# A change to a kernel

A Trainium2 kernel in raw Bass for eight cores. Each change is traced through the code before it is run; then its result is given, and at the end why.

## The inputs

From the reference program:

~~~python
D_MODEL = 2048
BATCH = 1
SEQ = 256
DEPTH = 1
D_MIX = D_MODEL
D_CONV = D_MIX // 2
CONV_GROUPS = 16
CONV_WIDTH = 3
D_MLSTM = D_MIX - D_CONV
MLSTM_HEADS = 4
MLSTM_HEAD_DIM = D_MLSTM // MLSTM_HEADS
MLSTM_CHUNK = 64
N_KEYS = 128
N_EXPERTS = N_KEYS * N_KEYS
PEER_HEADS = 8
PEER_TOPK = 16
D_KEY = 256
PEER_BLOCK = 128
EPS = 1e-6
D_IN_PROJ = 3 * D_CONV + 4 * D_MLSTM + 2 * MLSTM_HEADS
kernel_name = "hymba_conv_mlstm_peer_layer"
_drawn_inputs = setup_inputs
def setup_inputs(seed: int = 0) -> dict:
    key = jax.random.key(seed)
    ks = jax.random.split(key, 16)
    f32 = jnp.float32
    nrm = lambda k, shape, s: jax.random.normal(k, shape, f32) * s
    x = jax.random.normal(ks[0], (BATCH, SEQ, D_MODEL), f32)
    norm_mix_g = 1.0 + nrm(ks[1], (DEPTH, D_MODEL), 0.02)
    w_in = nrm(ks[2], (DEPTH, D_MODEL, D_IN_PROJ), D_MODEL ** -0.5)
    b_igate = nrm(ks[3], (DEPTH, MLSTM_HEADS), 0.1)
    b_fgate = jnp.linspace(3.0, 6.0, MLSTM_HEADS, dtype=f32)[None, :] + nrm(ks[4], (DEPTH, MLSTM_HEADS), 0.1)
    conv_w = nrm(ks[5], (DEPTH, CONV_WIDTH, D_CONV), CONV_WIDTH ** -0.5)
    mlstm_norm_g = 1.0 + nrm(ks[6], (DEPTH, D_MLSTM), 0.02)
    w_out = nrm(ks[7], (DEPTH, D_MIX, D_MODEL), D_MIX ** -0.5)
    norm_ffn_g = 1.0 + nrm(ks[8], (DEPTH, D_MODEL), 0.02)
    w_query = nrm(ks[9], (DEPTH, D_MODEL, PEER_HEADS * D_KEY), D_MODEL ** -0.5)
    sub_keys_1 = nrm(ks[10], (DEPTH, N_KEYS, D_KEY // 2), (D_KEY // 2) ** -0.5)
    sub_keys_2 = nrm(ks[11], (DEPTH, N_KEYS, D_KEY // 2), (D_KEY // 2) ** -0.5)
    expert_u = nrm(ks[12], (DEPTH, N_EXPERTS, D_MODEL), D_MODEL ** -0.5)
    expert_v = nrm(ks[13], (DEPTH, N_EXPERTS, D_MODEL), PEER_HEADS ** -0.5)
    norm_final_g = 1.0 + nrm(ks[14], (D_MODEL,), 0.02)
    return {"x": x, "norm_mix_g": norm_mix_g, "w_in": w_in, "b_igate": b_igate,
            "b_fgate": b_fgate, "conv_w": conv_w, "mlstm_norm_g": mlstm_norm_g,
            "w_out": w_out, "norm_ffn_g": norm_ffn_g, "w_query": w_query,
            "sub_keys_1": sub_keys_1, "sub_keys_2": sub_keys_2, "expert_u": expert_u,
            "expert_v": expert_v, "norm_final_g": norm_final_g}
def setup_inputs(seed=0):
    import zlib
    import numpy as np
    out = dict(_drawn_inputs(seed))
    spreads = {}
    factors = {'b_igate': 200.0, 'mlstm_norm_g': 11.384, 'norm_final_g': 21.516, 'norm_ffn_g': 11.915}
    for name, (base, spread) in spreads.items():
        noise = np.random.default_rng([zlib.crc32(name.encode()), seed]).standard_normal(out[name].shape)
        drawn = base * np.exp(spread * noise) if base else spread * noise
        out[name] = __import__('jax').numpy.asarray(drawn.astype(out[name].dtype))
    for name, factor in factors.items():
        out[name] = (out[name] * factor).astype(out[name].dtype)
    return out
~~~

## The kernel

This version passes the check below. Parts that the changes do not touch are left out, as marked.

~~~python
from contextlib import ExitStack
import concourse.bass as bass
from concourse import mybir
ALU = mybir.AluOpType
ACT = mybir.ActivationFunctionType
AX_X = mybir.AxisListType.X
F32 = mybir.dt.float32
U32 = mybir.dt.uint32
P = 128
CORES = 8
EPS = 1e-6
LOWEST = -3.4028234663852886e38
FAR = 1e30
EXP_FLOOR = -200.0
T, D = 256, 2048
OWN = T // CORES
C = D // P
UC = C // 2
NH, DH = 4, 256
DC, DM = 1024, 1024
NK, DK = 128, 128
PH, TOPK = 8, 16
HALF = TOPK // 2
BLOCK = D // 4
UW = 2048
MATRICES = (("q", 8), ("k", 8), ("cx", 8), ("cc", 8), ("v", 8), ("cb", 8), ("o", 8), ("out", 16),
            ("query0", 8), ("query1", 8))
FIRST = {}
WEIGHT_TILES = 0
# ... lines 30 to 32 left out
SLOTS = 16
SMALL = {}
SMALL_W = 0
# ... lines 36 to 39 left out
def hybrid_layer(nc, x, small, gains, weights, expert_u, expert_v, out):
    with ExitStack() as ctx:
        def sb(name, shape, dt=F32):
            return ctx.enter_context(nc.sbuf_tensor(name, shape, dt))
        def sem(name):
            return ctx.enter_context(nc.semaphore(name))
# ... lines 46 to 50 left out
        G = work[:, 0:D]
        GT = work[:, D:2 * D].rearrange("p (k m) -> p k m", m=P)
# ... lines 53 to 60 left out
        same_token, iota16 = part("same_token"), place[:, 0:TOPK]
# ... lines 62 to 66 left out
        Z, E, LF, F_SUM, A, ONES, VALID = (rows[:, i, :] for i in range(7))
        SEEN_BIAS = rows[:, 3, :]
# ... lines 69 to 72 left out
        mixT = sb("mixT", [P, C, OWN])
        x1, xn2, u_nat = G[:, 0:BLOCK], G[:, BLOCK:2 * BLOCK], G[:, 3 * BLOCK:4 * BLOCK]
        xn2T = G[:, 2 * BLOCK:3 * BLOCK].rearrange("p (c m) -> p c m", m=P)
        mixer = work[:, D:2 * D].rearrange("p (i n) -> p i n", n=T)
# ... lines 77 to 82 left out
        X_SQ, X_MS, X_ROOT, X_INV, X_TMP = (col(2 * i, 2) for i in range(5))
        M_MAX, F_OWN, M_T, LIMIT, NQ, DEN = (col(10 + i) for i in range(6))
        SQ, MS, ROOT, INV, TMP, WARM, EPS_COL = (col(16 + i) for i in range(7))
        area = x_nat[:, :, :].rearrange("p a d -> p (a d)")
        taken = [0]
        def after_window(words):
            taken[0] += words
            assert taken[0] <= 2 * D
            return area[:, taken[0] - words:taken[0]]
# ... lines 92 to 98 left out
        idx_f = after_window(TOPK)
        gate, dots, acts = pairs(TOPK), pairs(TOPK), pairs(TOPK)
        total = after_window(2)
        spread = after_window(2 * TOPK * OWN).rearrange("p (g k t) -> p g k t", g=2, t=OWN)
        idx, v_idx = sb("idx", [P, 2, TOPK], U32), sb("v_idx", [P, 2, TOPK], U32)
        unused = after_window(TOPK)
        products = [xnT[:, i * UC:(i + 1) * UC, :].rearrange("p k t -> p (k t)") for i in range(2)]
        ps = ctx.enter_context(nc.psum_tensor("ps", [P, 8, 512], F32))
        flat = ps[:, :, :].rearrange("p b n -> p (b n)")
        chunks = flat.rearrange("p (k t) -> p k t", t=T)
        x_rep = flat[:, 0:D]
        gathered = [sem(f"gathered{s}") for s in range(SLOTS)]
        landed = [sem(f"landed{s}") for s in range(SLOTS)]
        x_landed = [sem(f"x_landed{a}") for a in range(2)]
        small_landed, gains_landed, out_stored = sem("small_landed"), sem("gains_landed"), sem("out_stored")
        constants, own_taken, own_copied = sem("constants"), sem("own_taken"), sem("own_copied")
        gains_spread, gains_copied = sem("gains_spread"), sem("gains_copied")
        tile_used, dotted, summed = sem("tile_used"), sem("dotted"), sem("summed")
        dve_step, warm = sem("dve_step"), sem("warm")
        x_squared, x_mean, x_root, x_inv, xs_dve, xs_act = (
            sem("x_squared"), sem("x_mean"), sem("x_root"), sem("x_inv"), sem("xs_dve"), sem("xs_act"))
        x_turned, xnT_dve, xnT_act = sem("x_turned"), sem("xnT_dve"), sem("xnT_act")
        gate_w_ready, gates_done, gate_act, gate_dve = (
            sem("gate_w_ready"), sem("gates_done"), sem("gate_act"), sem("gate_dve"))
        q_copied, q_turned, qT_ready = sem("q_copied"), sem("q_turned"), sem("qT_ready")
        G_copied, G_turned, GT_ready, S_done, sw_ready, sw_turned, swT_ready = (
            sem("G_copied"), sem("G_turned"), sem("GT_ready"), sem("S_done"), sem("sw_ready"),
            sem("sw_turned"), sem("swT_ready"))
        sx_done, sxT_ready, h_ready, h_squared, h_mean, h_root = (
            sem("sx_done"), sem("sxT_ready"), sem("h_ready"), sem("h_squared"), sem("h_mean"),
            sem("h_root"))
        cx_copied, u_ready, u_turned, uT_ready = (
            sem("cx_copied"), sem("u_ready"), sem("u_turned"), sem("uT_ready"))
        cb_copied, cb_turned, conv_ready = (
            sem("cb_copied"), sem("cb_turned"), sem("conv_ready"))
        o_ready, ml_ready, ml_turned, mix_ready = (
            sem("o_ready"), sem("ml_ready"), sem("ml_turned"), sem("mix_ready"))
        x1_ready, squared, sum_done, root_done, xn2_ready, xn2_turned, xn2T_ready, rep_done = (
            sem("x1_ready"), sem("squared"), sem("sum_done"), sem("root_done"),
            sem("xn2_ready"), sem("xn2_turned"), sem("xn2T_ready"), sem("rep_done"))
        s_done, s_copied, soft_in, soft_out, idx_ready, acts_ready, v_idx_ready, spread_ready = (
            sem("s_done"), sem("s_copied"), sem("soft_in"), sem("soft_out"), sem("idx_ready"), sem("acts_ready"),
            sem("v_idx_ready"), sem("spread_ready"))
        out_ready = sem("out_ready")
        def slot(n):
            return n % SLOTS
        def wait_landed(eng, n):
            if n < WEIGHT_TILES:
                eng.wait_ge(landed[slot(n)], 16 * (n // SLOTS + 1))
            else:
                eng.wait_ge(gathered[slot(n)], 16 * ((n - WEIGHT_TILES) // SLOTS + 1))
        def u_tile(g, k):
            return WEIGHT_TILES + TOPK * g + k
        def v_tile(g, k):
            return u_tile(g, k) + 2 * TOPK
        def last_of(name):
            return FIRST[name] + dict(MATRICES)[name]
        def free_slot(eng, n):
            before = n - SLOTS
            if before < 0:
                return
            if before < WEIGHT_TILES:
                eng.wait_ge(tile_used, before + 1)
                return
            m = before - WEIGHT_TILES
            if m < 2 * TOPK:
                eng.wait_ge(dotted, m + 1)
            else:
                eng.wait_ge(summed, m - 2 * TOPK + 1)
        with nc.Block() as block:
            @block.sync
            def _(sp):
                for a in range(2):
                    sp.dma_start(x_nat[:, a, :], x[a * P:(a + 1) * P, :]).then_inc(x_landed[a], 16)
                for n in range(WEIGHT_TILES):
                    free_slot(sp, n)
                    sp.dma_start(ring[:, slot(n), :], weights[n]).then_inc(landed[slot(n)], 16)
                sp.wait_ge(out_ready, 1)
                sp.dma_start(out, x1).then_inc(out_stored, 16)
                sp.wait_ge(out_stored, 16)
            @block.gpsimd
            def _(pool):
                pool.memset(ident, 0.0).then_inc(constants, 1)
                pool.iota(place[:, :], [[1, T]], base=0, channel_multiplier=0,
                          allow_small_or_imprecise_dtypes=True).then_inc(constants, 1)
                pool.wait_ge(constants, 2)
                pool.affine_select(out=ident, in_=ident, compare_op=ALU.not_equal, fill=1.0, base=0,
                                   pattern=[[-1, P]], channel_multiplier=1).then_inc(constants, 1)
                pool.wait_ge(small_landed, 16)
                for g in range(2):
                    src = part("gate_w").rearrange("p (k n) -> p k n", k=C)[:, :, g * NH:(g + 1) * NH]
                    nc.gpsimd.tensor_copy(gate_w[:, g, :, :].rearrange("p k (h t) -> p k h t", h=NH),
                                          src.unsqueeze(3).broadcast_to([P, C, NH, OWN])).then_inc(gate_w_ready, 1)
                for g in range(2):
                    for k in range(TOPK):
                        if k % HALF == 0:
                            pool.wait_ge(idx_ready, 2 * g + k // HALF + 1)
                        n = u_tile(g, k)
                        free_slot(pool, n)
                        pool.indirect_dma_start(
                            ring[:, slot(n), :], None, expert_u,
                            bass.IndirectOffsetOnAxis(ap=idx[:, g, k:k + 1], axis=0))\
                            .then_inc(gathered[slot(n)], 16)
                for g in range(2):
                    pool.wait_ge(v_idx_ready, g + 1)
                    for k in range(TOPK):
                        n = v_tile(g, k)
                        free_slot(pool, n)
                        pool.indirect_dma_start(
                            ring[:, slot(n), :], None, expert_v,
                            bass.IndirectOffsetOnAxis(ap=v_idx[:, g, k:k + 1], axis=0),
                            bounds_check=NK * NK - 1, oob_is_err=False).then_inc(gathered[slot(n)], 16)
            @block.tensor
            def _(pe):
                def weight_tile(n):
                    wait_landed(pe, n)
                    return ring[:, slot(n), :]
                def project(name, lhs, groups, bank):
                    rows_of, width = P // groups, 1024 // groups
                    for i in range(8):
                        w = weight_tile(FIRST[name] + i)
                        for kk in range(2):
                            k = 2 * i + kk
                            for g in range(groups):
                                last = nc.tensor.matmul(
                                    ps[g * rows_of:(g + 1) * rows_of, bank, 0:width], lhs(k, g),
                                    w[:, kk * 1024 + g * width:kk * 1024 + (g + 1) * width],
                                    start=k == 0, stop=k == C - 1)
                        last.then_inc(tile_used, 1)
                own = lambda k, g: xnT[:, k, T - OWN:T]
                own_and_before = lambda k, g: xnT[:, k, T - 64:T]
                pe.wait_ge(constants, 3)
                pe.wait_ge(x_landed[1], 16)
                for b in range(4):
                    last = nc.tensor.matmul(ps[b * OWN:(b + 1) * OWN, 7, :], ident[:, P - OWN:P],
                                            x_nat[:, 1, b * BLOCK:(b + 1) * BLOCK], start=True, stop=True)
                last.then_inc(own_taken, 1)
                pe.wait_ge(xs_dve, 1)
                pe.wait_ge(xs_act, 1)
                pe.wait_ge(own_copied, 1)
                for k in range(C):
                    for a in range(2):
                        last = nc.tensor.transpose(chunks[:, k, a * P:(a + 1) * P], x_nat[:, a, k * P:(k + 1) * P], ident)
                    if k % 2 == 1:
                        last.then_inc(x_turned, 1)
                pe.wait_ge(gate_w_ready, 2)
                for g in range(2):
                    for k in range(C):
                        if g == 0 and k % 2 == 0:
                            pe.wait_ge((xnT_dve, xnT_act)[k // 2 % 2], k // 4 * 2 + 2)
                        last = nc.tensor.matmul(ps[:, 0, g * T:(g + 1) * T], gate_w[:, g, k, :], xnT[:, k, :],
                                                start=k == 0, stop=k == C - 1)
                    last.then_inc(gates_done, 1)
                pe.wait_ge(gains_landed, 16)
                for i in range(2):
                    last = nc.tensor.matmul(ps[:, 2 + i, :], gain_rows[:, 2 * BLOCK:], gain_rows[:, i * BLOCK:(i + 1) * BLOCK],
                                            start=True, stop=True)
                last.then_inc(gains_spread, 1)
                project("q", own, NH, 1)
                pe.wait_ge(q_copied, 1)
                for c in range(2):
                    last = nc.tensor.transpose(ps[:, 1, T + c * P:T + (c + 1) * P], q_sb[:, c * P:(c + 1) * P], ident)
                last.then_inc(q_turned, 1)
                def turn_G(j):
                    pe.wait_ge(G_copied, j + 1)
                    if j >= 2:
                        pe.wait_ge(GT_ready, j - 1)
                    for c in range(4):
                        last = nc.tensor.transpose(ps[:, 2 + j % 2, c * P:(c + 1) * P],
                                                   G[:, j * BLOCK + c * P:j * BLOCK + (c + 1) * P], ident)
                    last.then_inc(G_turned, 1)
                pe.wait_ge(qT_ready, 1)
                pe.wait_ge(gains_copied, 2)
                for j in range(4):
                    for c in range(2):
                        w = weight_tile(FIRST["k"] + 2 * j + c)
                        for h in range(NH):
                            last = nc.tensor.matmul(ps[h * OWN:(h + 1) * OWN, 4 + j, :],
                                                    qT[:, c, h * OWN:(h + 1) * OWN],
                                                    w[:, h * BLOCK:(h + 1) * BLOCK], start=c == 0, stop=c == 1)
# ... lines 279 to 282 left out
                for k in range(C):
                    if k % 4 == 0:
                        pe.wait_ge(GT_ready, k // 4 + 1)
                    last = nc.tensor.matmul(ps[:, 1, 0:T], GT[:, k, :], xnT[:, k, :], start=k == 0, stop=k == C - 1)
                last.then_inc(S_done, 1)
                project("cx", own_and_before, 2, 2)
                project("cc", own_and_before, 2, 3)
                pe.wait_ge(sw_ready, 1)
                for a in range(2):
                    last = nc.tensor.transpose(ps[:, 1, T + a * P:T + (a + 1) * P], sw[:, a * P:(a + 1) * P], ident)
                last.then_inc(sw_turned, 1)
                pe.wait_ge(swT_ready, 1)
                for k in range(C):
                    for a in range(2):
                        last = nc.tensor.matmul(ps[:, 4 + k // 4, k % 4 * P:(k % 4 + 1) * P],
                                                x_nat[:, a, k * P:(k + 1) * P], swT[:, a, :],
                                                start=a == 0, stop=a == 1)
                    if k % 4 == 3:
                        last.then_inc(sx_done, 1)
                pe.wait_ge(u_ready, 1)
                for c in range(4):
                    last = nc.tensor.transpose(ps[:, 2, c * P:(c + 1) * P], u_nat[:, c * P:(c + 1) * P], ident)
                last.then_inc(u_turned, 1)
                pe.wait_ge(sxT_ready, 4)
                project("v", lambda k, h: sxT[:, k, h * OWN:(h + 1) * OWN], NH, 0)
                project("cb", own, NH, 1)
                project("o", own, NH, 3)
                pe.wait_ge(cb_copied, 1)
                for c in range(2):
                    last = nc.tensor.transpose(ps[:, 1, T + c * P:T + (c + 1) * P], cb_sb[:, c * P:(c + 1) * P], ident)
                last.then_inc(cb_turned, 1)
                pe.wait_ge(conv_ready, 1)
                for k in range(C):
                    if k == C // 2:
                        pe.wait_ge(ml_ready, 1)
                        for c in range(2):
                            last = nc.tensor.transpose(ps[:, 3, T + c * P:T + (c + 1) * P],
                                                       sig_o[:, c * P:(c + 1) * P], ident)
                        last.then_inc(ml_turned, 1)
                        pe.wait_ge(mix_ready, 1)
                    w = weight_tile(FIRST["out"] + k)
                    for b in range(4):
                        last = nc.tensor.matmul(ps[b * OWN:(b + 1) * OWN, 4, :], mixT[:, k, :],
                                                w[:, b * BLOCK:(b + 1) * BLOCK], start=k == 0, stop=k == C - 1)
                    last.then_inc(tile_used, 1)
                def sum_blocks(r):
                    pe.wait_ge(squared, r + 1)
                    nc.tensor.matmul(ps[:, 5, 0:1], same_token, SQ, start=True, stop=True).then_inc(sum_done, 1)
                sum_blocks(0)
                pe.wait_ge(xn2_ready, 1)
                for c in range(4):
                    last = nc.tensor.transpose(ps[:, 6, c * P:(c + 1) * P], xn2[:, c * P:(c + 1) * P], ident)
                last.then_inc(xn2_turned, 1)
                for b in range(4):
                    last = nc.tensor.matmul(ps[:, b, :], same_token[b * OWN:(b + 1) * OWN, :],
                                            xn2[b * OWN:(b + 1) * OWN, :], start=True, stop=True)
                last.then_inc(rep_done, 1)
                pe.wait_ge(xn2T_ready, 1)
                for g in range(2):
                    project(f"query{g}", lambda k, h: xn2T[:, k % 4, k // 4 * OWN:(k // 4 + 1) * OWN], NH, 4 + g)
                    pe.wait_ge(q_copied, g + 2)
                    for c in range(2):
                        last = nc.tensor.transpose(ps[:, 4 + g, T + c * P:T + (c + 1) * P],
                                                   q_sb[:, c * P:(c + 1) * P], ident)
                    last.then_inc(q_turned, 1)
                    pe.wait_ge(qT_ready, g + 2)
                    for s in range(2):
                        last = nc.tensor.matmul(ps[:, 7 - g, s * NK:(s + 1) * NK], qT[:, s, :], keys[:, s, :],
                                                start=True, stop=True)
                    last.then_inc(s_done, 1)
                nc.tensor.matmul(ps[:, 4, :], ident, x1, start=True, stop=False, skip_group_check=True)
                for g in range(2):
                    pe.wait_ge(spread_ready, g + 1)
                    for k in range(TOPK):
                        v = weight_tile(v_tile(g, k))
                        for b in range(4):
                            last = nc.tensor.matmul(ps[b * OWN:(b + 1) * OWN, 4, :], spread[:, g, k, :],
                                                    v[:, b * BLOCK:(b + 1) * BLOCK], start=False,
                                                    stop=g == 1 and k == TOPK - 1, skip_group_check=True)
                        last.then_inc(summed, 1)
                sum_blocks(1)
            @block.scalar
            def _(act):
                act.dma_start(smalls[:, :], small).then_inc(small_landed, 16)
                act.dma_start(gain_rows, gains).then_inc(gains_landed, 16)
                act.wait_ge(warm, 1)
                nc.scalar.activation(WARM, WARM, ACT.Sqrt).then_inc(warm, 1)
                for a in range(2):
                    act.wait_ge(x_landed[a], 16)
                    nc.scalar.activation(xnT[:, a * UC:(a + 1) * UC, :].rearrange("p k t -> p (k t)"), x_nat[:, a, :], ACT.Square,
                                         accum_out=X_SQ[:, a:a + 1]).then_inc(x_squared, 1)
                act.wait_ge(x_mean, 1)
                nc.scalar.activation(X_ROOT, X_MS, ACT.Sqrt).then_inc(x_root, 1)
                act.wait_ge(x_inv, 1)
                act.wait_ge(own_taken, 1)
                nc.scalar.activation(x_nat[:, 1, :], x_nat[:, 1, :], ACT.Copy, scale=X_INV[:, 1:2]).then_inc(xs_act, 1)
                act.wait_ge(small_landed, 16)
                for k in range(C):
                    if k // 2 % 2 == 1:
                        act.wait_ge(x_turned, k // 2 + 1)
                        nc.scalar.activation(xnT[:, k, :], chunks[:, k, :], ACT.Copy, scale=g_mix[:, k:k + 1])\
                            .then_inc(xnT_act, 1)
                act.wait_ge(gate_dve, 1)
                nc.scalar.activation(E, E, ACT.Exp, scale=-1.0).then_inc(gate_act, 1)
                act.wait_ge(gate_dve, 2)
                nc.scalar.activation(E, E, ACT.Ln).then_inc(gate_act, 1)
                act.wait_ge(gate_dve, 3)
                nc.scalar.activation(LIMIT, M_T, ACT.Exp, scale=-1.0).then_inc(gate_act, 1)
                nc.scalar.activation(E, A, ACT.Exp).then_inc(gate_act, 1)
                act.wait_ge(gains_spread, 1)
# ... lines 393 to 396 left out
                for j in range(4):
                    act.wait_ge(tile_used, FIRST["k"] + 2 * (j + 1))
                    nc.scalar.activation(G[:, j * BLOCK:(j + 1) * BLOCK], ps[:, 4 + j, :], ACT.Copy, scale=DH ** -0.5)\
                        .then_inc(G_copied, 1)
                act.wait_ge(sw_turned, 1)
# ... lines 402 to 404 left out
                nc.scalar.activation(u_nat, ps[:, 2, :], ACT.Copy).then_inc(cx_copied, 1)
                act.wait_ge(u_turned, 1)
                nc.scalar.activation(uT[:, :, :].rearrange("p (b c) t -> p c b t", b=2),
                                     ps[:, 2, :].rearrange("p (c b t) -> p c b t", c=4, b=2), ACT.Copy)\
                    .then_inc(uT_ready, 1)
                act.wait_ge(h_ready, 1)
                nc.scalar.activation(q_sb[:, :], h_sb, ACT.Square, accum_out=SQ).then_inc(h_squared, 1)
                act.wait_ge(h_mean, 1)
                nc.scalar.activation(ROOT, MS, ACT.Sqrt).then_inc(h_root, 1)
                act.wait_ge(tile_used, last_of("cb"))
                nc.scalar.activation(cb_sb, ps[:, 1, 0:T], ACT.Copy).then_inc(cb_copied, 1)
                act.wait_ge(tile_used, last_of("o"))
                nc.scalar.activation(sig_o, ps[:, 3, 0:DH], ACT.Sigmoid).then_inc(o_ready, 1)
                act.wait_ge(o_ready, 1)
                nc.scalar.activation(WARM, WARM, ACT.Sqrt)
                def root_of_mean(r):
                    act.wait_ge(sum_done, r + 1)
                    nc.scalar.activation(ROOT, ps[:, 5, 0:1], ACT.Sqrt, scale=1.0 / D, bias=EPS_COL).then_inc(root_done, 1)
                act.wait_ge(x1_ready, 1)
                nc.scalar.activation(xn2, x1, ACT.Square, accum_out=SQ).then_inc(squared, 1)
                root_of_mean(0)
                for g in range(2):
                    act.wait_ge(tile_used, last_of(f"query{g}"))
                    nc.scalar.activation(q_sb[:, :], ps[:, 4 + g, 0:T], ACT.Copy).then_inc(q_copied, 1)
                    act.wait_ge(s_done, g + 1)
                    nc.scalar.activation(scores[:, :, :].rearrange("p s n -> p (s n)"), ps[:, 7 - g, 0:2 * NK], ACT.Copy)\
                        .then_inc(s_copied, 1)
                    act.wait_ge(soft_in, g + 1)
                    nc.scalar.activation(gate[:, g, :], gate[:, g, :], ACT.Exp).then_inc(soft_out, 1)
                for g in range(2):
                    act.wait_ge(dotted, TOPK * (g + 1))
                    nc.scalar.activation(acts[:, g, :], dots[:, g, :], ACT.Gelu).then_inc(acts_ready, 1)
                nc.scalar.activation(WARM, WARM, ACT.Sqrt)
                act.wait_ge(summed, 2 * TOPK)
                nc.scalar.activation(xn2, ps[:, 4, :], ACT.Square, accum_out=SQ).then_inc(squared, 1)
                root_of_mean(1)
            @block.vector
            def _(dve):
                steps = [0]
                def chain(ins):
                    steps[0] += 1
                    ins.then_inc(dve_step, 1)
                    dve.wait_ge(dve_step, steps[0])
                def inverse_root(ms, root, inv, tmp):
                    chain(nc.vector.reciprocal(inv, root))
                    chain(nc.vector.scalar_tensor_tensor(out=tmp, in0=inv, scalar=-0.5, in1=inv, op0=ALU.mult, op1=ALU.mult))
                    chain(nc.vector.tensor_tensor(tmp, tmp, ms, ALU.mult))
                    chain(nc.vector.scalar_tensor_tensor(out=inv, in0=tmp, scalar=1.5, in1=inv, op0=ALU.add, op1=ALU.mult))
                nc.vector.memset(WARM, 1.0).then_inc(warm, 1)
                nc.vector.memset(EPS_COL, EPS)
                chain(nc.vector.memset(ONES, 1.0))
                dve.wait_ge(own_taken, 1)
                nc.vector.tensor_copy(x_own[:, :], ps[:, 7, :]).then_inc(own_copied, 1)
                dve.wait_ge(x_squared, 2)
                nc.vector.tensor_scalar(X_MS, X_SQ, 1.0 / D, EPS, ALU.mult, ALU.add).then_inc(x_mean, 1)
                dve.wait_ge(x_mean, 1)
                dve.wait_ge(x_root, 1)
# ... lines 462 to 475 left out
                dve.wait_ge(gates_done, 2)
                chain(nc.vector.tensor_scalar(Z, ps[:, 0, T:2 * T], part("b_f"), None, ALU.add))
                nc.vector.scalar_tensor_tensor(out=E, in0=Z, scalar=-1.0, in1=Z, op0=ALU.mult, op1=ALU.max)\
                    .then_inc(gate_dve, 1)
                chain(nc.vector.scalar_tensor_tensor(out=A, in0=ps[:, 0, 0:T], scalar=part("b_i"), in1=SEEN_BIAS,
                                                     op0=ALU.add, op1=ALU.add))
                dve.wait_ge(gate_act, 1)
                nc.vector.tensor_scalar(E, E, 1.0, None, ALU.add).then_inc(gate_dve, 1)
                dve.wait_ge(gate_act, 2)
                chain(nc.vector.scalar_tensor_tensor(out=LF, in0=Z, scalar=0.0, in1=E, op0=ALU.min, op1=ALU.subtract))
                chain(nc.vector.tensor_tensor(LF, LF, VALID, ALU.mult))
                chain(nc.vector.tensor_tensor_scan(F_SUM, ONES, LF, 0.0, ALU.mult, ALU.add))
                chain(nc.vector.tensor_tensor(A, A, F_SUM, ALU.subtract))
                chain(nc.vector.tensor_reduce(M_MAX, A, AX_X, ALU.max))
                chain(nc.vector.tensor_scalar(M_MAX, M_MAX, 0.0, None, ALU.max))
                chain(nc.vector.tensor_tensor(Z[:, 0:OWN], F_SUM[:, T - OWN:T], same_token[:, 0:OWN], ALU.mult))
                chain(nc.vector.tensor_reduce(F_OWN, Z[:, 0:OWN], AX_X, ALU.add))
                chain(nc.vector.tensor_tensor(M_T, F_OWN, M_MAX, ALU.add))
                nc.vector.tensor_scalar(A, A, M_MAX, EXP_FLOOR, ALU.subtract, ALU.max).then_inc(gate_dve, 1)
                dve.wait_ge(q_turned, 1)
# ... lines 496 to 503 left out
                dve.wait_ge(sw_ready, 1)
                chain(nc.vector.tensor_reduce(NQ, sw[:, :], AX_X, ALU.add))
                chain(nc.vector.scalar_tensor_tensor(out=DEN, in0=NQ, scalar=-1.0, in1=NQ, op0=ALU.mult, op1=ALU.max))
                chain(nc.vector.tensor_tensor(DEN, DEN, LIMIT, ALU.max))
# ... lines 508 to 516 left out
                def tap(w, dst):
                    return nc.vector.tensor_tensor(dst, uT[:, :, 30 + w:30 + w + OWN],
                                                   taps[:, w, :].unsqueeze(2).broadcast_to([P, 8, OWN]), ALU.mult)
                dve.wait_ge(uT_ready, 1)
                chain(tap(0, conv_y))
                for w in (1, 2):
                    chain(tap(w, conv_t))
                    chain(nc.vector.tensor_tensor(conv_y, conv_y, conv_t, ALU.add))
                dve.wait_ge(tile_used, last_of("v"))
                nc.vector.tensor_scalar(h_sb, ps[:, 0, 0:DH], DEN, None, ALU.mult).then_inc(h_ready, 1)
                dve.wait_ge(h_squared, 1)
                nc.vector.tensor_scalar(MS, SQ, 1.0 / DH, EPS, ALU.mult, ALU.add).then_inc(h_mean, 1)
                dve.wait_ge(h_mean, 1)
                dve.wait_ge(h_root, 1)
                inverse_root(MS, ROOT, INV, TMP)
                dve.wait_ge(cb_turned, 1)
                nc.vector.tensor_tensor(mixT[:, 0:8, :].rearrange("p (g c) t -> p g c t", c=2),
                                        ps[:, 1, T:2 * T].rearrange("p (c g t) -> p g c t", c=2, g=NH),
                                        conv_y.rearrange("p (g c) t -> p g c t", c=2), ALU.mult)\
                    .then_inc(conv_ready, 1)
                dve.wait_ge(o_ready, 1)
                nc.vector.scalar_tensor_tensor(out=sig_o, in0=h_sb, scalar=INV, in1=sig_o,
                                               op0=ALU.mult, op1=ALU.mult).then_inc(ml_ready, 1)
                dve.wait_ge(ml_turned, 1)
                nc.vector.tensor_tensor(mixT[:, 8:16, :].rearrange("p (h c) t -> p c h t", c=2),
                                        ps[:, 3, T:2 * T].rearrange("p (c h t) -> p c h t", c=2, h=NH),
                                        g_ml.unsqueeze(3).broadcast_to([P, 2, NH, OWN]), ALU.mult).then_inc(mix_ready, 1)
                def inverse_root_of_mean(r):
                    dve.wait_ge(root_done, r + 1)
                    chain(nc.vector.tensor_scalar(MS, ps[:, 5, 0:1], 1.0 / D, EPS, ALU.mult, ALU.add))
                    chain(nc.vector.reciprocal(INV, ROOT))
                    chain(nc.vector.scalar_tensor_tensor(out=TMP, in0=INV, scalar=MS, in1=INV, op0=ALU.mult, op1=ALU.mult))
                    chain(nc.vector.tensor_scalar(TMP, TMP, -0.5, 1.5, ALU.mult, ALU.add))
                dve.wait_ge(tile_used, last_of("out"))
                nc.vector.tensor_tensor(x1, ps[:, 4, :], x_own[:, :], ALU.add).then_inc(x1_ready, 1)
                dve.wait_ge(squared, 1)
                dve.wait_ge(gains_copied, 2)
                chain(nc.vector.tensor_tensor(xn2, x1, g_ffn[:, :], ALU.mult))
                inverse_root_of_mean(0)
                nc.vector.tensor_scalar(xn2, xn2, INV, TMP, ALU.mult, ALU.mult).then_inc(xn2_ready, 1)
                dve.wait_ge(xn2_turned, 1)
                nc.vector.tensor_copy(xn2T[:, :, :].rearrange("p c m -> p (c m)"), ps[:, 6, :]).then_inc(xn2T_ready, 1)
                def top8(groups):
                    for src, values, places, _ in groups:
                        last = nc.vector.max(values[:, 0:HALF], src)
                    chain(last)
                    for src, values, places, _ in groups:
                        last = nc.vector.max_index(places[:, 0:HALF], values[:, 0:HALF], src)
                    return last
                def next8(groups):
                    for src, values, _, spare in groups:
                        last = nc.vector.match_replace(spare, values[:, 0:HALF], src, LOWEST)
                    chain(last)
                    for _, values, _, spare in groups:
                        last = nc.vector.max(values[:, HALF:], spare)
                    chain(last)
                    for _, values, places, spare in groups:
                        last = nc.vector.max_index(places[:, HALF:], values[:, HALF:], spare)
                    return last
                def experts_of(g, i):
                    ks = slice(i * HALF, (i + 1) * HALF)
                    spots = [P, 2, HALF, TOPK]
                    nc.vector.tensor_scalar(half_i[:, 0, ks], best_i[:, ks], 4, None, ALU.logical_shift_right)
# ... lines 580 to 583 left out
                    chain(nc.vector.tensor_tensor(match[:, :, ks, :], match[:, :, ks, :],
                                                  top_f.unsqueeze(2).broadcast_to(spots), ALU.mult))
                    chain(nc.vector.tensor_reduce(found[:, :, ks], match[:, :, ks, :], AX_X, ALU.add))
                    chain(nc.vector.scalar_tensor_tensor(out=idx_f[:, ks], in0=found[:, 0, ks], scalar=float(NK),
                                                         in1=found[:, 1, ks], op0=ALU.mult, op1=ALU.add))
                    nc.vector.tensor_copy(idx[:, g, ks], idx_f[:, ks]).then_inc(idx_ready, 1)
                def query_turned(g):
                    dve.wait_ge(q_turned, g + 2)
                    nc.vector.tensor_copy(qT[:, :, :].rearrange("p c m -> p (c m)"), ps[:, 4 + g, T:2 * T])\
                        .then_inc(qT_ready, 1)
                def choose(g):
# ... lines 595 to 598 left out
                    chain(nc.vector.tensor_tensor(cand.rearrange("p (a b) -> p a b", b=TOPK),
                                                  top_v[:, 0, :].unsqueeze(2).broadcast_to([P, TOPK, TOPK]),
                                                  top_v[:, 1, :].unsqueeze(1).broadcast_to([P, TOPK, TOPK]), ALU.add))
                    nc.vector.tensor_copy(top_f, top_i)
                    by_pair = [(cand, best_v, best_i, left[:, 0, :])]
# ... lines 604 to 609 left out
                    dve.wait_ge(soft_out, g + 1)
                    chain(nc.vector.tensor_reduce(total[:, g:g + 1], gate[:, g, :], AX_X, ALU.add))
                    chain(nc.vector.reciprocal(total[:, g:g + 1], total[:, g:g + 1]))
                    chain(nc.vector.tensor_scalar(gate[:, g, :], gate[:, g, :], total[:, g:g + 1], None, ALU.mult))
                def dot(g, k):
                    n = u_tile(g, k)
                    done = TOPK * g + k
                    if done >= 2:
                        dve.wait_ge(dotted, done - 1)
                    wait_landed(dve, n)
                    u = ring[:, slot(n), :]
                    nc.vector.scalar_tensor_tensor(out=products[k % 2], in0=u, scalar=1.0, in1=x_rep, op0=ALU.mult, op1=ALU.mult,
                                                   accum_out=dots[:, g, k:k + 1]).then_inc(dotted, 1)
                def weigh(g):
                    dve.wait_ge(acts_ready, g + 1)
                    chain(nc.vector.tensor_tensor(acts[:, g, :], acts[:, g, :], gate[:, g, :], ALU.mult))
                    chain(nc.vector.tensor_scalar(unused, acts[:, g, :], 0.0, float(NK * NK), ALU.is_equal, ALU.mult))
                    nc.vector.tensor_tensor(v_idx[:, g, :], unused, idx[:, g, :], ALU.add).then_inc(v_idx_ready, 1)
                    nc.vector.tensor_tensor(spread[:, g, :, :], acts[:, g, :].unsqueeze(2).broadcast_to([P, TOPK, OWN]),
                                            same_token[:, 0:OWN].unsqueeze(1).broadcast_to([P, TOPK, OWN]), ALU.mult)\
                        .then_inc(spread_ready, 1)
                query_turned(0)
                choose(0)
                query_turned(1)
                choose(1)
                dve.wait_ge(rep_done, 1)
                for g in range(2):
                    for k in range(TOPK):
                        dot(g, k)
                    weigh(g)
                dve.wait_ge(squared, 2)
                chain(nc.vector.tensor_tensor(x1, ps[:, 4, :], g_final[:, :], ALU.mult))
                inverse_root_of_mean(1)
                nc.vector.tensor_scalar(x1, x1, INV, TMP, ALU.mult, ALU.mult).then_inc(out_ready, 1)
def build_program():
    nc = bass.Bass("TRN2", target_bir_lowering=False)
    dram = lambda name, shape, kind="ExternalInput": nc.dram_tensor(name, shape, F32, kind=kind).ap()
    hybrid_layer(nc, dram("x_window", (T, D)), dram("small", (P, SMALL_W)), dram("gains", (4, 2 * BLOCK + P)),
                 dram("weights", (WEIGHT_TILES, P, UW)), dram("expert_u", (NK * NK, D)), dram("expert_v", (NK * NK, D)),
                 dram("out", (P, BLOCK), "ExternalOutput"))
    return nc
def kernel(x, norm_mix_g, w_in, b_igate, b_fgate, conv_w, mlstm_norm_g, w_out, norm_ffn_g, w_query, sub_keys_1,
           sub_keys_2, expert_u, expert_v, norm_final_g):
    import numpy as np
    from concourse.bass_utils import run_bass_kernel_spmd
    arr = lambda a: np.asarray(a)
    x, w_in, w_out, w_query = arr(x)[0], arr(w_in)[0], arr(w_out)[0], arr(w_query)[0]
    def two_chunks(w):
        return w.reshape(8, 2, P, 1024).transpose(0, 2, 1, 3).reshape(8, P, UW)
# ... lines 659 to 668 left out
    shared = {
        "g_mix": chunk_cols(arr(norm_mix_g)[0]),
        "gate_w": w_in[:, -2 * NH:].reshape(C, P, 2 * NH).transpose(1, 0, 2).reshape(P, -1),
        "b_i": by_head(arr(b_igate)[0]), "b_f": by_head(arr(b_fgate)[0]),
        "same_token": (token[:, None] == token[None, :]).astype(np.float32),
        "taps": arr(conv_w)[0].reshape(3, DC // P, P).transpose(2, 0, 1).reshape(P, -1),
        "g_ml": arr(mlstm_norm_g)[0].reshape(NH, 2, P).transpose(2, 1, 0).reshape(P, -1),
# ... lines 676 to 692 left out
~~~

## The check

Each version is built for the chip and then run in the instruction-level simulator with its race detector on. The run must end, and the outputs must be finite and agree with the reference within bounds. A version can fail by a data race, a semaphore race, a deadlock, NaN or inf, wrong values, a read of memory that it has not written, or a refusal by the build. The simulator fills memory that was never written with NaN and refuses most reads of bytes that still belong to an earlier tile.

## Change 1, to the kernel above

~~~diff
--- before.py
+++ after.py
@@ -111,6 +111,7 @@
         landed = [sem(f"landed{s}") for s in range(SLOTS)]
         x_landed = [sem(f"x_landed{a}") for a in range(2)]
         small_landed, gains_landed, out_stored = sem("small_landed"), sem("gains_landed"), sem("out_stored")
+        rest_stored = sem("rest_stored")
         constants, own_taken, own_copied = sem("constants"), sem("own_taken"), sem("own_copied")
         gains_spread, gains_copied = sem("gains_spread"), sem("gains_copied")
         tile_used, dotted, summed = sem("tile_used"), sem("dotted"), sem("summed")
@@ -139,7 +140,8 @@
         s_done, s_copied, soft_in, soft_out, idx_ready, acts_ready, v_idx_ready, spread_ready = (
             sem("s_done"), sem("s_copied"), sem("soft_in"), sem("soft_out"), sem("idx_ready"), sem("acts_ready"),
             sem("v_idx_ready"), sem("spread_ready"))
-        out_ready = sem("out_ready")
+        y_sum_done, y_root_done, out_ready = (
+            sem("y_sum_done"), sem("y_root_done"), sem("out_ready"))
         def slot(n):
             return n % SLOTS
         def wait_landed(eng, n):
@@ -174,8 +176,9 @@
                     free_slot(sp, n)
                     sp.dma_start(ring[:, slot(n), :], weights[n]).then_inc(landed[slot(n)], 16)
                 sp.wait_ge(out_ready, 1)
-                sp.dma_start(out, x1).then_inc(out_stored, 16)
+                sp.dma_start(out[:, 0:T], x1[:, 0:T]).then_inc(out_stored, 16)
                 sp.wait_ge(out_stored, 16)
+                sp.wait_ge(rest_stored, 16)
             @block.gpsimd
             def _(pool):
                 pool.memset(ident, 0.0).then_inc(constants, 1)
@@ -325,10 +328,8 @@
                         last = nc.tensor.matmul(ps[b * OWN:(b + 1) * OWN, 4, :], mixT[:, k, :],
                                                 w[:, b * BLOCK:(b + 1) * BLOCK], start=k == 0, stop=k == C - 1)
                     last.then_inc(tile_used, 1)
-                def sum_blocks(r):
-                    pe.wait_ge(squared, r + 1)
-                    nc.tensor.matmul(ps[:, 5, 0:1], same_token, SQ, start=True, stop=True).then_inc(sum_done, 1)
-                sum_blocks(0)
+                pe.wait_ge(squared, 1)
+                nc.tensor.matmul(ps[:, 5, 0:1], same_token, SQ, start=True, stop=True).then_inc(sum_done, 1)
                 pe.wait_ge(xn2_ready, 1)
                 for c in range(4):
                     last = nc.tensor.transpose(ps[:, 6, c * P:(c + 1) * P], xn2[:, c * P:(c + 1) * P], ident)
@@ -360,7 +361,8 @@
                                                     v[:, b * BLOCK:(b + 1) * BLOCK], start=False,
                                                     stop=g == 1 and k == TOPK - 1, skip_group_check=True)
                         last.then_inc(summed, 1)
-                sum_blocks(1)
+                pe.wait_ge(squared, 2)
+                nc.tensor.matmul(ps[:, 5, 0:1], same_token, SQ, start=True, stop=True).then_inc(y_sum_done, 1)
             @block.scalar
             def _(act):
                 act.dma_start(smalls[:, :], small).then_inc(small_landed, 16)
@@ -417,12 +419,10 @@
                 nc.scalar.activation(sig_o, ps[:, 3, 0:DH], ACT.Sigmoid).then_inc(o_ready, 1)
                 act.wait_ge(o_ready, 1)
                 nc.scalar.activation(WARM, WARM, ACT.Sqrt)
-                def root_of_mean(r):
-                    act.wait_ge(sum_done, r + 1)
-                    nc.scalar.activation(ROOT, ps[:, 5, 0:1], ACT.Sqrt, scale=1.0 / D, bias=EPS_COL).then_inc(root_done, 1)
                 act.wait_ge(x1_ready, 1)
                 nc.scalar.activation(xn2, x1, ACT.Square, accum_out=SQ).then_inc(squared, 1)
-                root_of_mean(0)
+                act.wait_ge(sum_done, 1)
+                nc.scalar.activation(ROOT, ps[:, 5, 0:1], ACT.Sqrt, scale=1.0 / D, bias=EPS_COL).then_inc(root_done, 1)
                 for g in range(2):
                     act.wait_ge(tile_used, last_of(f"query{g}"))
                     nc.scalar.activation(q_sb[:, :], ps[:, 4 + g, 0:T], ACT.Copy).then_inc(q_copied, 1)
@@ -437,7 +437,10 @@
                 nc.scalar.activation(WARM, WARM, ACT.Sqrt)
                 act.wait_ge(summed, 2 * TOPK)
                 nc.scalar.activation(xn2, ps[:, 4, :], ACT.Square, accum_out=SQ).then_inc(squared, 1)
-                root_of_mean(1)
+                act.wait_ge(y_sum_done, 1)
+                nc.scalar.activation(ROOT, ps[:, 5, 0:1], ACT.Sqrt, scale=1.0 / D, bias=EPS_COL).then_inc(y_root_done, 1)
+                act.wait_ge(out_ready, 2)
+                act.dma_start(out[:, T:], x1[:, T:]).then_inc(rest_stored, 16)
             @block.vector
             def _(dve):
                 steps = [0]
@@ -541,9 +544,10 @@
                 nc.vector.tensor_tensor(mixT[:, 8:16, :].rearrange("p (h c) t -> p c h t", c=2),
                                         ps[:, 3, T:2 * T].rearrange("p (c h t) -> p c h t", c=2, h=NH),
                                         g_ml.unsqueeze(3).broadcast_to([P, 2, NH, OWN]), ALU.mult).then_inc(mix_ready, 1)
-                def inverse_root_of_mean(r):
-                    dve.wait_ge(root_done, r + 1)
+                def inverse_root_of_mean(summed_up, rooted):
+                    dve.wait_ge(summed_up, 1)
                     chain(nc.vector.tensor_scalar(MS, ps[:, 5, 0:1], 1.0 / D, EPS, ALU.mult, ALU.add))
+                    dve.wait_ge(rooted, 1)
                     chain(nc.vector.reciprocal(INV, ROOT))
                     chain(nc.vector.scalar_tensor_tensor(out=TMP, in0=INV, scalar=MS, in1=INV, op0=ALU.mult, op1=ALU.mult))
                     chain(nc.vector.tensor_scalar(TMP, TMP, -0.5, 1.5, ALU.mult, ALU.add))
@@ -552,7 +556,7 @@
                 dve.wait_ge(squared, 1)
                 dve.wait_ge(gains_copied, 2)
                 chain(nc.vector.tensor_tensor(xn2, x1, g_ffn[:, :], ALU.mult))
-                inverse_root_of_mean(0)
+                inverse_root_of_mean(sum_done, root_done)
                 nc.vector.tensor_scalar(xn2, xn2, INV, TMP, ALU.mult, ALU.mult).then_inc(xn2_ready, 1)
                 dve.wait_ge(xn2_turned, 1)
                 nc.vector.tensor_copy(xn2T[:, :, :].rearrange("p c m -> p (c m)"), ps[:, 6, :]).then_inc(xn2T_ready, 1)
@@ -639,8 +643,9 @@
                     weigh(g)
                 dve.wait_ge(squared, 2)
                 chain(nc.vector.tensor_tensor(x1, ps[:, 4, :], g_final[:, :], ALU.mult))
-                inverse_root_of_mean(1)
-                nc.vector.tensor_scalar(x1, x1, INV, TMP, ALU.mult, ALU.mult).then_inc(out_ready, 1)
+                inverse_root_of_mean(y_sum_done, y_root_done)
+                for half in (slice(0, T), slice(T, 2 * T)):
+                    nc.vector.tensor_scalar(x1[:, half], x1[:, half], INV, TMP, ALU.mult, ALU.mult).then_inc(out_ready, 1)
 def build_program():
     nc = bass.Bass("TRN2", target_bir_lowering=False)
     dram = lambda name, shape, kind="ExternalInput": nc.dram_tensor(name, shape, F32, kind=kind).ap()
~~~

### Trace

1. The diff, hunk by hunk:
   - Adds semaphore `rest_stored`.
   - Adds `y_sum_done` and `y_root_done`; `out_ready` stays.
   - sync: stores `out[:, 0:T]` from `x1[:, 0:T]`, then also waits for `rest_stored`.
   - tensor: `sum_blocks(0)` is written inline and still increments `sum_done`.
   - tensor: `sum_blocks(1)` is written inline and now increments `y_sum_done`; PSUM bank 5, column 0.
   - scalar: `root_of_mean(0)` inline, on `sum_done` and `root_done`.
   - scalar: `root_of_mean(1)` inline, on `y_sum_done` and `y_root_done`; then a wait for `out_ready` 2 and a store of `x1[:, T:]`.
   - vector: `inverse_root_of_mean(summed_up, rooted)` waits for the sum, reads bank 5 into `MS`, then waits for the root.
   - vector: first call takes `sum_done, root_done`.
   - vector: second call takes `y_sum_done, y_root_done`; the final scaling is split into halves.

2. New semaphores. The printed code makes about 104 (32 for the slots, the rest singles). Three more gives about 107, under the 256 that a NeuronCore has. `rest_stored` has one DMA increment of 16 and one wait for 16. `y_sum_done` and `y_root_done` each get one increment of 1 and waits for 1. `sum_done` and `root_done` now also stop at 1. Every wait has exactly one increment that meets it. No count is wrong.

3. `out_ready`. The loop runs for `slice(0, 256)`, then `slice(256, 512)`. After the first trip the value is 1, after the second 2. The sync queue waits for 1 and reads words 0..255 of `x1`; the scalar queue waits for 2 and reads words 256..511. Could value 1 come from the second half? Both increments come from VectorE, which the Trainium skill describes as a strict FIFO, so the first instruction's completion gives 1. The second trip writes words that the first DMA does not read. This closes.

4. Stores. `x1` is `G[:, 0:512]`; `out` is `[128, 512]`. Each DMA moves `[128, 256]` fp32, 1 KiB per partition, on HWDGE queues, with disjoint bytes in DRAM. Sync ends only after `out_stored` 16 and `rest_stored` 16, so neither store is left unfinished. The scalar queue has no later work that could hold the store back. Closed on legality and on completion.

5. Deadlock in the tail. PE waits for `squared` 2, given by ACT after `summed` 32. PE gives `y_sum_done`; ACT gives `y_root_done`; DVE waits for both and gives `out_ready` 1 and 2; ACT waits for 2 only after its root. In the first round DVE waits for `sum_done` 1, then `root_done` 1, both of which precede any need of `xn2_ready`. No cycle.

6. SBUF in the moved helper. DVE writes `MS` while ACT may still be writing `ROOT`: these are different columns, `col(16 + i)` with i = 1 and 2. ACT reads PSUM and `EPS_COL`, not `MS`. `reciprocal(INV, ROOT)` comes after the wait for `rooted`, so `ROOT` is complete. In round two ACT rewrites `ROOT` only after `y_sum_done`, long after the round-one reciprocal that led to `xn2_ready`. `chain` orders `MS` before its later readers. Closed.

7. PE's rewrites of bank 5. After round one `project("query1")` writes bank 5. Has DVE's earlier read of column 0 finished? It lies before `xn2_ready`, and so does ACT's root, because DVE waits for `root_done` before it signals. PE waits for `xn2_ready` 1 and `xn2T_ready` 1 first. In round two PE writes column 0 again after `squared` 2; the earlier users of bank 5, the ACT copy `q_copied` 3 and the DVE copy `qT_ready` 3, were both waited for by PE. Closed.

8. ACT against DVE on bank 5. The old helper began with `dve.wait_ge(root_done, r + 1)`, so DVE read `ps[:, 5, 0:1]` only after ACT's `Sqrt` had finished reading it. Now ACT does `act.wait_ge(sum_done, 1)` and reads `ps[:, 5, 0:1]`, and DVE does `dve.wait_ge(summed_up, 1)` with `summed_up` equal to `sum_done` and reads the same `ps[:, 5, 0:1]`. Does anything order the two? `dve.wait_ge(rooted, 1)` comes after the DVE read, and ACT waits for nothing that DVE does after its read. So nothing does. Both touch all 128 partitions, hence every quadrant of bank 5.

9. Does a pair of reads matter? In ordinary memory it would not, since neither changes bytes. For PSUM the Trainium skill says that two engines on one bank and quadrant at once raise `PSUM_COLLISION`, with ScalarE read against VectorE read measured among the cases and wrong data possible for the readers. Does an earlier instruction on DVE push the reads apart? In round one DVE first runs `chain(nc.vector.tensor_tensor(xn2, x1, g_ffn[:, :], ALU.mult))`, over 512 columns, while PE forms its sum; that shifts time but gives no order. In round two the product from bank 4 into `x1` does the same. Both rounds stay open.

10. Do the printed neighbours tolerate such sharing? `chunks` are split by `k // 2 % 2`, so ACT takes odd banks there. The last product waits for `squared` 2, not only `summed` 32, which puts DVE's read of bank 4 behind ACT's. `cb_copied` and `q_copied` put PE's writes behind ACT's reads of a half-filled bank. The printed same-bank pairs checked here are serialized by a semaphore; the new pair on bank 5 has none. Some copies are left out, but they do not touch this pair.

11. Values. Aside from a collision, `MS`, `ROOT` and the Newton step read the same numbers as before, and the split scaling is elementwise, with the same `INV` and `TMP`. No source of NaN, stale data or wrong value remains in the printed lines. The builder has nothing new to refuse: every operand keeps its engine and memory, and partition 0 starts all of them.

12. Weighing. The stores, counts and SBUF orders close. The one open item is the unordered ScalarE and VectorE read of PSUM bank 5, met first at `inverse_root_of_mean(sum_done, root_done)` and again at the end. It is a missing order on every schedule, though an actual overlap in time depends on the schedule, and a checker that ignores pairs of reads would let it through. The forecast is a PSUM bank conflict, reported as a data race.

Verdict before the run: it fails with a data race (chance of passing: 34 in 100).

### Result

The version failed with a data race.

~~~text
PsumBankConflict: PSUM bank conflict (core 0): DVE READ(ps) and the earlier Activation READ(ps) both use PSUM bank 5, partitions 0-31, and nothing orders them: the earlier instruction is Activation instruction #36 and engine DVE is only synchronized with Activation instructions through #35.
Prior Instruction I-1529 : ACT Activation out=[dt.float32@stat_set+18:[[32, 128], [1, 1]]] in=[dt.float32@ps_set+2560:[[4096, 128], [1, 1]], dt.float32@stat_set+22:[[32, 128], [1, 1]], 0.00048828125, 0] func=ActivationFunctionType.Sqrt  update:S[root_done]++1
Current Instruction I-1700 : DVE TensorScalarPtr out=[dt.float32@stat_set+17:[[32, 128], [1, 1]]] in=[dt.float32@ps_set+2560:[[4096, 128], [1, 1]], 0.00048828125, 0.000001] op0=AluOpType.mult reverse0=False op1=AluOpType.add reverse1=False apply_transpose=False is_tensor_scalar_addr=False is_scalar_tensor_tensor=False is_tensor_tensor_scan=False negate_second_output=False  update:S[dve_step]++1
~~~

## Trying a fix

Step 8 found it: DVE instruction I-1700 forms `MS` from `ps[:, 5, 0:1]` while Activation instruction #36 (I-1529, the `Sqrt`) reads it. DVE is synchronized only through #35. Giving each reader its own bank keeps the early `MS`; moving the `rooted` wait up would undo it.

~~~diff
--- before.py
+++ after.py
@@ -330,5 +330,6 @@
                     last.then_inc(tile_used, 1)
                 pe.wait_ge(squared, 1)
-                nc.tensor.matmul(ps[:, 5, 0:1], same_token, SQ, start=True, stop=True).then_inc(sum_done, 1)
+                nc.tensor.matmul(ps[:, 5, 0:1], same_token, SQ, start=True, stop=True)
+                nc.tensor.matmul(ps[:, 6, 0:1], same_token, SQ, start=True, stop=True).then_inc(sum_done, 1)
                 pe.wait_ge(xn2_ready, 1)
                 for c in range(4):
@@ -363,5 +364,6 @@
                         last.then_inc(summed, 1)
                 pe.wait_ge(squared, 2)
-                nc.tensor.matmul(ps[:, 5, 0:1], same_token, SQ, start=True, stop=True).then_inc(y_sum_done, 1)
+                nc.tensor.matmul(ps[:, 5, 0:1], same_token, SQ, start=True, stop=True)
+                nc.tensor.matmul(ps[:, 6, 0:1], same_token, SQ, start=True, stop=True).then_inc(y_sum_done, 1)
             @block.scalar
             def _(act):
@@ -547,5 +549,5 @@
                 def inverse_root_of_mean(summed_up, rooted):
                     dve.wait_ge(summed_up, 1)
-                    chain(nc.vector.tensor_scalar(MS, ps[:, 5, 0:1], 1.0 / D, EPS, ALU.mult, ALU.add))
+                    chain(nc.vector.tensor_scalar(MS, ps[:, 6, 0:1], 1.0 / D, EPS, ALU.mult, ALU.add))
                     dve.wait_ge(rooted, 1)
                     chain(nc.vector.reciprocal(INV, ROOT))
~~~

ACT reads bank 5 and DVE reads bank 6 in both rounds; the increment sits on the second matmul, so it covers both. Bank 6 is the new risk. In round one its next writer, the `xn2` transposes, waits for `xn2_ready`, after the `MS` read. In round two `squared` 2 follows ACT's copy of the scores. Earlier bank 6 copies partly rest on left-out lines, likely finished by `sxT_ready` 4. The split stores use disjoint bytes. Chance of passing: 91 in 100.

The patched version passed the check.

The pass confirms the bank 5 fault, and nothing hidden behind it was reported. The failing message shows that nothing orders the two reads of bank 5; it does not show that one ran while the other did, as the try's "while" suggests. This is a cure: `MS` still forms without waiting for the root, and the split stores stay. It gives up column 0 of bank 6 and adds one matmul to each round; ACT now waits for both matmuls. Neither round's edit was run alone. The check reported no conflict on bank 6, but the left-out lines that the forecast leaned on for its earlier copies cannot be read here. Nothing was run on a chip.

## Why change 1 failed

The rule that decides the case is the Trainium skill's, on its PSUM page: two engines must not use one bank and quadrant at once, and two reads count. Before the change `dve.wait_ge(root_done, r + 1)` opened the helper. It looked late for the data, but it kept DVE's read behind ACT's `Sqrt`.

On a chip the skill's measured runs show ScalarE read against VectorE read raising `PSUM_COLLISION`, with readers mostly getting wrong data if the reads overlap. Overlap here is not run.

The trace in hindsight. The forecast was right. Step 8 decided it, and step 9 supplied the read-against-read rule.

Step 10 is right that ACT takes the odd banks of `chunks`: two 256-word chunks fill a 512-word bank, so `k // 2` is the bank.

Step 11's "every operand keeps its engine and memory" is too wide: the store of `x1[:, T:]` moves from the sync queue to the scalar queue, as step 4 allows for, and nothing turned on it. Step 2's "about 104" is exact for the printed code: 32 for the slots and 72 others.

The failing run settles step 12's doubt whether the checker ignores pairs of reads: it does not. The second round's pair, which step 9 left open, has the same missing order; the message names only the first. The patched version separates both pairs and passes, which does not show that the second alone would have been reported.

To carry over. When a change moves a wait below a PSUM read so that one producer releases both ScalarE and VectorE, check whether the two touch the same bank and quadrant, even if both only read. A wait that looked too late for the data may have been what kept the two engines apart.
